# A change to a kernel

A Trainium2 kernel in Tile. Each change is traced through the code before it is run; then its result is given, and at the end why.

## The inputs

From the reference program:

~~~python
D_MODEL = 1024
BATCH = 1
SEQ = 512
DEPTH = 1
CHUNK = 64
CONV_WIDTH = 31
CONV_DIM = D_MODEL
RWKV_DIM = D_MODEL
RWKV_HEAD = 64
RWKV_HEADS = RWKV_DIM // RWKV_HEAD
DECAY_LORA = 64
AAA_LORA = 64
GATE_LORA = 128
D_FF = 4 * D_MODEL
N_BRANCH = 2
RMS_EPS = 1e-6
LN_EPS = 1e-5
GN_EPS = 64e-5
RWKV_COLS = 3 * RWKV_DIM + DECAY_LORA + AAA_LORA + GATE_LORA
IN_COLS = 2 * CONV_DIM + RWKV_COLS + N_BRANCH * D_MODEL
kernel_name = 'hybrid_conformer_rwkv7_adaln_block'
_first_inputs = setup_inputs
_narrow_inputs = setup_inputs
~~~

The reference program's inputs, by name, type and shape:

~~~text
x: float32 [1, 512, 1024]
c: float32 [1, 1024]
w_ada: float32 [1, 1024, 6144]
b_ada: float32 [1, 6144]
g_norm1: float32 [1, 1024]
w_in: float32 [1, 1024, 7424]
conv_w: float32 [1, 31, 1024]
conv_b: float32 [1, 1024]
conv_ln_g: float32 [1, 1024]
conv_ln_b: float32 [1, 1024]
w_conv_pw: float32 [1, 1024, 1024]
b_conv_pw: float32 [1, 1024]
rwkv_mix: float32 [1, 3328]
rwkv_w0: float32 [1, 1024]
rwkv_w2: float32 [1, 64, 1024]
rwkv_a0: float32 [1, 1024]
rwkv_a2: float32 [1, 64, 1024]
rwkv_g2: float32 [1, 128, 1024]
rwkv_k_k: float32 [1, 1024]
rwkv_k_a: float32 [1, 1024]
rwkv_r_k: float32 [1, 16, 64]
rwkv_gn_g: float32 [1, 1024]
rwkv_gn_b: float32 [1, 1024]
w_rwkv_o: float32 [1, 1024, 1024]
w_out: float32 [1, 1024, 1024]
g_norm2: float32 [1, 1024]
w_ff1: float32 [1, 1024, 4096]
w_ff2: float32 [1, 4096, 1024]
g_final: float32 [1024]
~~~

## The kernel

This version passes the check below.

~~~python
from contextlib import ExitStack
import concourse.bass as bass
import concourse.tile as tile
from concourse import mybir
from concourse._compat import with_exitstack
F32 = mybir.dt.float32
F32R = mybir.dt.float32r
AF = mybir.ActivationFunctionType
ALU = mybir.AluOpType
AX = mybir.AxisListType
PSUM = bass.MemoryType.PSUM
P = 128
T = 512
D = 1024
KC = 8
C = 64
NCH = 8
TAPS = 31
PAD = TAPS - 1
KAPPA = 0.6065306597126334
VEC = {}
_n = 0
for _name, _w in (
    ("c", 8), ("b_ada", 48), ("g_norm1", 8), ("conv_b", 8), ("ln_g", 8), ("ln_b", 8), ("b_pw", 8),
    ("mix", 26), ("w0", 8), ("a0", 8), ("k_k", 8), ("k_a", 8), ("r_k", 8), ("gn_g", 8), ("gn_b", 8),
    ("g_norm2", 8), ("g_final", 8), ("conv_w", 8 * TAPS),
):
    VEC[_name] = (_n, _w)
    _n += _w
NVEC = _n
CST = {}
_n = 0
for _name, _w in (("e4", 512), ("ident", 128), ("gmask", 128), ("blk", 128), ("blk32", 32)):
    CST[_name] = (_n, _w)
    _n += _w
NCST = _n
@with_exitstack
def tile_block(ctx: ExitStack, tc: tile.TileContext, xT, vec, cst, x0, w_ada, w_in, w2a2, g2w,
               w_pw, w_o, w_out, w_ff1, w_ff2, out, dbg=None):
    nc = tc.nc
    sb = ctx.enter_context(tc.tile_pool(name="sb", bufs=1))
    pools = {}
    ps = ctx.enter_context(tc.tile_pool(name="ps", bufs=1, space=PSUM))
    dve, act, pool, pe = nc.vector, nc.scalar, nc.gpsimd, nc.tensor
    cnt = [0]
    def nm(s):
        cnt[0] += 1
        return f"{s}{cnt[0]}"
    A2 = {"BK", "Pt", "s4", "X", "tm", "TT", "kk", "co", "w2t"}
    def t2k(shape=(P, T), dt=F32, tag="t2k", bufs=9):
        home = sb if tag == "t2k" else pools["A2" if tag in A2 else "A"]
        return home.tile(list(shape), dt, name=nm(tag), tag=tag, bufs=bufs)
    def b8(dt=F32, shape=(P, 4, T)):
        return sb.tile(list(shape), dt, name=nm("b8"), tag="b8", bufs=4)
    def g8(dt=F32, shape=(P, 4, T)):
        return pools["B"].tile(list(shape), dt, name=nm("g8"), tag="g8", bufs=8)
    def psum(tag, bufs, shape=(P, T)):
        return ps.tile(list(shape), F32, name=nm(tag), tag=tag, bufs=bufs)
    def pmisc(shape=(P, T)):
        return psum("misc", 2, shape)
    vt = sb.tile([P, NVEC], F32, name="vt")
    ct = sb.tile([P, NCST], F32, name="ct")
    def V(name, j=0, w=1):
        o = VEC[name][0] + j
        return vt[:, o:o + w]
    def K(name):
        o, w = CST[name]
        return ct[:, o:o + w]
    ident, gmask, blk, blk32 = (K(n) for n in ("ident", "gmask", "blk", "blk32"))
    ones = sb.tile([P, P], F32, name="ones")
    pool.memset(ones, 1.0)
    cmask = sb.tile([P, T], F32, name="cmask")
    pool.memset(cmask, 1.0)
    pool.memset(cmask.rearrange("p (c t) -> p c t", t=C)[:, :, 0:1], 0.0)
    e4 = K("e4").rearrange("p (q c) -> p q c", c=P)
    cols = sb.tile([P, 136], F32, name="cols")
    ada = cols[:, 0:48]
    mix1 = cols[:, 48:74]
    ka1 = cols[:, 74:82]
    G1 = cols[:, 82:90]
    G2 = cols[:, 90:98]
    eps = cols[:, 98:101]
    csil = cols[:, 104:112]
    for i, e in enumerate((1e-6, 1e-5, 64e-5)):
        pool.memset(eps[:, i:i + 1], e)
    def ada_sum(m, half, pieces, alloc, by_pe=()):
        c0 = m * D + half * 512
        acc = sb.tile([P, 512], F32, name=nm("asum"), tag="asum", bufs=2)
        kc, first, rest = 0, True, []
        for n in pieces:
            wa = alloc(n)
            nc.sync.dma_start(wa, w_ada[kc * P:(kc + n) * P, c0:c0 + 512].rearrange("(k p) c -> p k c", p=P))
            for i in range(n):
                if kc in by_pe:
                    rest.append((wa[:, i, :], csil[:, kc:kc + 1]))
                elif first:
                    dve.tensor_scalar(acc, wa[:, i, :], csil[:, kc:kc + 1], None, ALU.mult)
                    first = False
                else:
                    dve.scalar_tensor_tensor(acc, wa[:, i, :], csil[:, kc:kc + 1], acc, ALU.mult, ALU.add)
                kc += 1
        return rest + [(acc, ones[:, 0:1])]
    def ada_col(m, sums):
        pc = psum("conv", 1, (P, 8))
        for half in range(2):
            for j in range(4):
                o = pc[:, half * 4 + j:half * 4 + j + 1]
                for i, (w, col) in enumerate(sums[half]):
                    pe.matmul(o, w[:, j * P:(j + 1) * P], col, start=i == 0, stop=i == len(sums[half]) - 1)
        dve.tensor_tensor(ada[:, m * 8:m * 8 + 8], pc, V("b_ada", m * 8, 8), ALU.add)
    def ada_part(m, pieces, alloc):
        ada_col(m, [ada_sum(m, half, pieces, alloc) for half in range(2)])
    def rms_sum(src, ssum, kc, eng):
        if kc == 0:
            act.activation(ssum, src, AF.Square)
        else:
            sq = sb.tile([P, T], F32, name=nm("nsq"), tag="nsq", bufs=2)
            act.activation(sq, src, AF.Square)
            eng.tensor_tensor(ssum, ssum, sq, ALU.add)
    def bcast_rows(dst, rows):
        for q in range(4):
            pe.matmul(dst[:, q * P:(q + 1) * P], e4[:, q, :], rows, start=True, stop=True)
    def rms_finish(ssum, ei, ps_alloc=pmisc):
        pq = ps_alloc((P, P))
        ssum = ssum if isinstance(ssum, list) else [ssum]
        for q in range(4):
            for i, sm in enumerate(ssum):
                pe.matmul(pq[32 * q:32 * q + 32, :], ones[:, 0:32], sm[:, q * P:(q + 1) * P], start=i == 0,
                          stop=i == len(ssum) - 1, tile_position=(0, 32 * q))
        rt = sb.tile([P, P], F32, name=nm("nrm"), tag="nrm", bufs=1)
        act.activation(rt, pq, AF.Sqrt, scale=1.0 / D, bias=eps[:, ei:ei + 1])
        dve.reciprocal(rt, rt)
        pr = ps_alloc((P, T))
        bcast_rows(pr, rt)
        return pr
    def pair(al=None):
        t = [(al or b8)(F32R) for _ in range(2)]
        return lambda kc: t[kc // 4][:, kc % 4, :]
    last, last_low = [None], [None]
    def wload(src, r0, c0, keep=None, eng=None):
        raw = (keep or sb).tile([P, KC, P], F32, name=nm("raw"), tag="kraw" if keep else "raw", bufs=4 if keep else 2)
        nc.sync.dma_start(raw, src[r0:r0 + D, c0:c0 + P].rearrange("(k p) c -> p k c", p=P))
        wH = sb.tile([P, KC, P], F32R, name=nm("wH"), tag="wH", bufs=2)
        wL = sb.tile([P, KC, P], F32R, name=nm("wL"), tag="wL", bufs=2)
        act.copy(wH, raw)
        i = (eng or pool).tensor_tensor(wL, raw, wH, ALU.subtract)
        if not eng:
            last_low[0] = i
        return wH, wL, raw
    def wmul(w, aH, aL):
        wH, wL, raw = w
        acc = psum("mm", 2)
        for kc in range(KC):
            pe.matmul(acc, wH[:, kc, :], aH(kc), start=kc == 0, stop=False)
            pe.matmul(acc, wH[:, kc, :], aL(kc), start=False, stop=False)
            last[0] = pe.matmul(acc, wL[:, kc, :], aH(kc), start=False, stop=kc == KC - 1)
        return acc
    def dense(src, r0, c0, aH, aL):
        return wmul(wload(src, r0, c0), aH, aL)
    def after_dense():
        return tc.issue_after(last[0].ins)
    def shift_col(dst, raw, col):
        with tc.issue_after(last_low[0].ins):
            pool.tensor_tensor(raw, raw, col.unsqueeze(2).to_broadcast([P, KC, P]), ALU.mult)
        red = t2k((P, P))
        dve.reduce_sum(red, raw.rearrange("p k c -> p c k"), AX.X)
        with after_dense():
            pe.matmul(dst, red, ones[:, 0:1], start=True, stop=True)
    def w_in_block(c0):
        return dense(w_in, 0, c0, hH, hL)
    def shifted(acc, dst, j):
        act.activation(dst, acc, AF.Copy, scale=mix1[:, j:j + 1])
        dve.scalar_tensor_tensor(dst[:, 1:T], acc[:, 0:T - 1], V("mix", j), dst[:, 1:T], ALU.mult, ALU.add)
    st0 = ExitStack()
    start = st0.enter_context(tc.tile_pool(name="start", bufs=1))
    nc.sync.dma_start(vt, vec)
    xt = [start.tile([P, 4, T], F32, name=nm("xb"), tag="xb", bufs=2) for i in range(2)]
    for i in range(4):
        nc.sync.dma_start(xt[i // 2][:, i % 2 * 2:i % 2 * 2 + 2, :], xT[i * 256:(i + 1) * 256].rearrange("(k p) t -> p k t", p=P))
    act.activation(csil, V("c", 0, 8), AF.Silu)
    x0f = lambda kc: xt[kc // 4][:, kc % 4, :]
    wan = lambda n: start.tile([P, n, 512], F32, name=nm("wa"), tag="wa", bufs=4)
    ssum = t2k()
    for kc in range(KC):
        rms_sum(x0f(kc), ssum, kc, dve)
    a0 = ada_sum(1, 0, (4, 4), wan, (5,))
    nc.sync.dma_start(ct[:, 0:512], cst[:, 0:512])
    pr = rms_finish(ssum, 0)
    rs = t2k()
    act.copy(rs, pr)
    for kc in range(KC):
        pool.tensor_tensor(x0f(kc), x0f(kc), rs, ALU.mult)
    a1 = ada_sum(1, 1, (4, 2, 2), wan, ())
    ada_col(1, [a0, a1])
    dve.scalar_tensor_tensor(G1, ada[:, 8:16], 1.0, V("g_norm1", 0, 8), ALU.add, ALU.mult)
    early = [D, 0, D + P, P]
    ew = [wload(w_in, 0, c0, start, eng) for c0, eng in zip(early[:2], (dve, pool))]
    gal = lambda dt: start.tile([P, 4, T], dt, name=nm("g8"), tag="g8", bufs=4)
    gH, gL = pair(gal), pair(gal)
    for kc in range(KC):
        act.activation(gH(kc), x0f(kc), AF.Copy, scale=G1[:, kc:kc + 1])
        dve.scalar_tensor_tensor(gL(kc), x0f(kc), G1[:, kc:kc + 1], gH(kc), ALU.mult, ALU.subtract)
    dve.tensor_scalar(mix1, V("mix", 0, 26), -1.0, 1.0, ALU.mult, ALU.add)
    dve.tensor_scalar(ka1, V("k_a", 0, 8), -1.0, 1.0, ALU.mult, ALU.add)
    eacc = []
    def early_mul(i):
        ea = start.tile([P, T], F32, name=nm("ea"), tag="ea", bufs=4)
        act.copy(ea, wmul(ew[i], gH, gL))
        eacc.append(ea)
    early_mul(0)
    early_mul(1)
    ew += [wload(w_in, 0, c0, start) for c0 in early[2:]]
    ada_part(0, (4, 4), wan)
    early_mul(2)
    early_mul(3)
    nc.sync.dma_start(ct[:, 512:], cst[:, 512:])
    hH, hL = pair(), pair()
    for kc in range(KC):
        t = t2k()
        dve.tensor_scalar(t, x0f(kc), G1[:, kc:kc + 1], ada[:, kc:kc + 1], ALU.mult, ALU.add)
        act.copy(hH(kc), t)
        dve.tensor_tensor(hL(kc), t, hH(kc), ALU.subtract)
    R0 = 2 * D
    xwa = sb.tile([P, T], F32, name="xwa")
    sgx = sb.tile([P, T], F32, name="sgx")
    shifted(w_in_block(R0 + 3 * D), xwa, 24)
    act.activation(xwa[0:64, :], xwa[0:64, :], AF.Tanh)
    shifted(w_in_block(R0 + 3 * D + P), sgx, 25)
    act.activation(sgx, sgx, AF.Sigmoid)
    pcol = psum("conv", 1, (P, 4))
    for i in range(4):
        shift_col(pcol[:, i:i + 1], ew[i][2], ada[:, 0:8])
    ecol = cols[:, 112:116]
    act.copy(ecol, pcol)
    zs = {}
    for p in range(2):
        act.activation(eacc[2 * p], eacc[2 * p], AF.Sigmoid, bias=ecol[:, 2 * p:2 * p + 1])
        zs[p] = sb.tile([P, PAD + T], F32, name=nm("z"), tag="z", bufs=3)
        pool.memset(zs[p][:, 0:PAD], 0.0)
        dve.scalar_tensor_tensor(zs[p][:, PAD:], eacc[2 * p + 1], ecol[:, 2 * p + 1:2 * p + 2], eacc[2 * p], ALU.add, ALU.mult)
    st0.close()
    csum = sb.tile([P, T], F32, name="csum")
    dram = ctx.enter_context(tc.tile_pool(name="dram", bufs=1, space=bass.MemoryType.DRAM))
    conv_d = [dram.tile([P, T], F32, name=f"conv{j}", tag=f"conv{j}") for j in range(KC)]
    def conv_in(p):
        acc_b = w_in_block(D + p * P)
        sz = t2k(tag="cv", bufs=2)
        act.activation(sz, acc_b, AF.Sigmoid)
        z = sb.tile([P, PAD + T], F32, name=nm("z"), tag="z", bufs=3)
        pool.memset(z[:, 0:PAD], 0.0)
        acc_a = w_in_block(p * P)
        dve.tensor_tensor(z[:, PAD:], acc_a, sz, ALU.mult)
        return z
    def conv_taps(p, z):
        acc = psum("conv", 1)
        w = lambda j: V("conv_w", p * TAPS + j)
        act.activation(acc, z[:, 0:T], AF.Identity, scale=w(0), bias=V("conv_b", p))
        o = csum if p == 0 else t2k(tag="co", bufs=1)
        for j in range(1, TAPS):
            dve.scalar_tensor_tensor(acc if j < TAPS - 1 else o, z[:, j:j + T], w(j), acc, ALU.mult, ALU.add)
        nc.sync.dma_start(conv_d[p], o)
        if p:
            (dve if p == 7 else pool).tensor_tensor(csum, csum, o, ALU.add)
    NB = 2
    yo_d = dram.tile([D, T], F32, name="yo_d")
    def r3(ap):
        return ap.rearrange("p (c t) -> p c t", t=C)
    def atile(tag, shape, bufs=1):
        return pools["A2" if tag in A2 else "A"].tile(list(shape), F32, name=nm(tag), tag=tag, bufs=bufs)
    class Grp:
        pass
    def group_k(g):
        G = Grp()
        blocks = [g * NB + b for b in range(NB)]
        G.k, G.a, G.sg, G.vb = [], [], [], []
        pss = pmisc((P, NB, P))
        for b, p in enumerate(blocks):
            k = t2k(tag="kk", bufs=2)
            shifted(w_in_block(R0 + D + p * P), k, 8 + p)
            G.k.append(k)
            w2t = pools["A2"].tile([P, P], F32, name=nm("w2t"), tag="w2t", bufs=2)
            nc.sync.dma_start(w2t, w2a2[:, p * P:(p + 1) * P])
            with after_dense():
                pw = pmisc()
                pe.matmul(pw, w2t[0:64, :], xwa[0:64, :], start=True, stop=True)
                pa = pmisc()
                pe.matmul(pa, w2t[64:128, :], xwa[64:128, :], start=True, stop=True)
            sg = t2k()
            act.activation(sg, pw, AF.Sigmoid, bias=V("w0", p))
            a = t2k()
            act.activation(a, pa, AF.Sigmoid, bias=V("a0", p))
            G.sg.append(sg)
            G.a.append(a)
        for b, p in enumerate(blocks):
            sq = t2k()
            act.activation(sq, G.k[b], AF.Square, scale=V("k_k", p))
            with after_dense():
                for q in range(4):
                    pe.matmul(pss[32 * q:32 * q + 32, b, :], blk32, sq[:, q * P:(q + 1) * P], start=True, stop=True,
                              tile_position=(0, 32 * q))
        rn = t2k((P, NB, P), tag="rn", bufs=1)
        G.sqrt = act.activation(rn, pss, AF.Sqrt)
        dve.tensor_scalar(rn, rn, 1e-12, None, ALU.max)
        dve.reciprocal(rn, rn)
        G.rn = rn
        return G
    def group_prep(g, G):
        blocks = [g * NB + b for b in range(NB)]
        G.AR = atile("AR", (P, NB, NCH, 2 * C))
        G.UV = atile("UV", (P, NB, NCH, 2, C))
        G.bkT = atile("bkT", (P, NB, NCH, 2, C))
        G.G = atile("G", (P, NB, 2, NCH, P))
        G.PC = atile("PC", (P, NB, NCH), 2)
        Pts, Pis, BKs, kps = [], [], [], []
        for b, p in enumerate(blocks):
            cum = G.sg[b]
            dve.tensor_tensor_scan(cum, cmask, cum, 0.0, ALU.mult, ALU.add)
            Pt = atile("Pt", (P, NCH, C + 1), 2)
            pool.memset(Pt[:, :, 0:1], 1.0)
            with tc.issue_after(G.sqrt.ins):
                act.activation(Pt[:, :, 1:], r3(cum), AF.Exp, scale=-KAPPA)
            pool.tensor_copy(G.PC[:, b, :], Pt[:, :, C])
            Pi = t2k()
            with tc.issue_after(G.sqrt.ins):
                act.activation(Pi, cum, AF.Exp, scale=KAPPA)
            Pts.append(Pt)
            Pis.append(Pi)
        def decay_k(b, p):
            k, a = G.k[b], G.a[b]
            prn = pmisc()
            with after_dense():
                bcast_rows(prn, G.rn[:, b, :])
            kkn = t2k()
            dve.scalar_tensor_tensor(kkn, k, V("k_k", p), prn, ALU.mult, ALU.mult)
            dve.scalar_tensor_tensor(G.AR[:, b, :, 0:C], r3(kkn), -1.0, Pts[b][:, :, 0:C], ALU.mult, ALU.mult)
            BK = atile("BK", (P, NCH, 3 * C), 2)
            pool.tensor_tensor(kkn, kkn, a, ALU.mult)
            dve.tensor_tensor(BK[:, :, C:2 * C], r3(kkn), r3(Pis[b]), ALU.mult)
            act.activation(a, a, AF.Identity, scale=V("k_a", p), bias=ka1[:, p:p + 1])
            kp = t2k()
            pool.tensor_tensor(kp, k, a, ALU.mult)
            dve.tensor_tensor(BK[:, :, 0:C], r3(kp), r3(Pis[b]), ALU.mult)
            act.copy(BK[64:128, :, 2 * C:3 * C], BK[64:128, :, 0:C])
            BKs.append(BK)
            kps.append(kp)
        def load_r(b, p):
            r = t2k()
            shifted(w_in_block(R0 + p * P), r, p)
            return r
        def mul_r(b, p, r):
            dve.tensor_tensor(G.AR[:, b, :, C:2 * C], r3(r), Pts[b][:, :, 1:], ALU.mult)
            dve.scalar_tensor_tensor(r, r, V("r_k", p), kps[b], ALU.mult, ALU.mult)
        def load_v(b, p):
            v = t2k()
            shifted(w_in_block(R0 + 2 * D + p * P), v, 16 + p)
            return v
        def products(b, p, r, v):
            BK = BKs[b]
            for cq in range(2):
                pt = pmisc((P, 4, 2, C))
                for i in range(4):
                    pe.transpose(pt[:, i].rearrange("p e t -> p (e t)"), BK[:, cq * 4 + i, 0:2 * C], ident)
                cs = slice(cq * 4, cq * 4 + 4)
                act.copy(G.bkT[:, b, cs, 0, :], pt[:, :, 0, :])
                act.copy(G.bkT[0:64, b, cs, 1, :], pt[64:128, :, 1, :])
                act.copy(G.bkT[64:128, b, cs, 1, :], pt[0:64, :, 1, :])
            for e in range(2):
                for cq in range(2):
                    pg = pmisc((P, 4, P))
                    for i in range(4):
                        c = cq * 4 + i
                        pe.matmul(pg[:, i, :], BK[64 * e:64 * e + 64, c, C * e:C * e + 2 * C],
                                  G.AR[64 * e:64 * e + 64, b, c, :], start=True, stop=True)
                    dve.tensor_tensor(G.G[:, b, e, cq * 4:cq * 4 + 4, :], pg,
                                      gmask.unsqueeze(1).to_broadcast([P, 4, P]), ALU.mult)
            pb = pmisc()
            pe.matmul(pb, blk, r, start=True, stop=True)
            G.vb.append(t2k(tag="vb", bufs=4))
            dve.tensor_tensor(G.vb[b], pb, v, ALU.mult)
            pv = pmisc((P, 4, 2, C))
            for i in range(4):
                pe.transpose(pv[:, i].rearrange("p e t -> p (e t)"), v[:, i * P:(i + 1) * P], ident)
            for par in range(2):
                for e in range(2):
                    act.copy(G.UV[64 * e:64 * e + 64, b, par::2, e, :], pv[64 * par:64 * par + 64, :, e, :])
        rs, vs = [], []
        rs.append(load_r(0, blocks[0]))
        decay_k(0, blocks[0])
        mul_r(0, blocks[0], rs[0])
        vs.append(load_v(0, blocks[0]))
        decay_k(1, blocks[1])
        rs.append(load_r(1, blocks[1]))
        mul_r(1, blocks[1], rs[1])
        with after_dense():
            products(0, blocks[0], rs[0], vs[0])
        vs.append(load_v(1, blocks[1]))
        with after_dense():
            products(1, blocks[1], rs[1], vs[1])
    def group_solve(G):
        U = NB * NCH
        AD = atile("s4", (P, 2, NB, NCH, 32), 2)
        for q in range(4):
            d, e = q % 2, 1 - q // 2
            for h in range(2):
                act.copy(AD[32 * q:32 * q + 32, h], G.G[32 * q:32 * q + 32, :, e, :, 32 * d:32 * d + 32])
        AT = atile("s4", (P, 32, 32), 2)
        dve.transpose(AT, AD.rearrange("p h b c t -> p t (h b c)"))
        X = atile("X", (P, 32, 16))
        nc.sync.dma_start(X, x0.rearrange("p (t c) -> p t c", c=16))
        tmp = atile("tm", (P, 144))
        for s in range(31):
            n, w = 31 - s, s // 2 + 1
            tv = tmp[:, 0:n * w].rearrange("p (t c) -> p t c", c=w)
            dve.tensor_tensor(tv, AT[:, s + 1:32, s].unsqueeze(2).to_broadcast([P, n, w]),
                              X[:, s, 0:w].unsqueeze(1).to_broadcast([P, n, w]), ALU.mult)
            dve.tensor_tensor(X[:, s + 1:32, 0:w], X[:, s + 1:32, 0:w], tv, ALU.add)
        Xf = atile("s4", (P, 32, 16, 2), 2)
        act.copy(Xf[:, :, :, 0], X)
        dve.stream_shuffle(Xf[:, :, :, 1], X, [(i + 16) % 32 for i in range(32)])
        Xv = Xf.rearrange("p t c h -> p t (c h)")
        T1 = atile("s4", (P, 32, 32), 2)
        dve.transpose(T1.rearrange("p u c -> p c u"), Xv.rearrange("p t c -> p c t"))
        TT = atile("TT", (P, 32, 32))
        G.solved = dve.transpose(TT.rearrange("p u t -> p t u"), Xv)
        for q in range(4):
            d, e = q % 2, 1 - q // 2
            act.copy(G.G[32 * q:32 * q + 32, :, e, :, 32 * d:32 * d + 32],
                     TT[32 * q:32 * q + 32, 0:U, :].rearrange("p (b c) t -> p b c t", b=NB))
        G.T1, G.TT = T1, TT
    def group_solve2(G):
        U = NB * NCH
        T1, TT = G.T1, G.TT
        W = atile("s4", (P, U, 32), 2)
        pw = pmisc((P, U, 32))
        px = pmisc((P, NB, NCH, 32))
        for lo in (0, 64):
            e = 1 - lo // 64
            for u in range(U):
                pe.matmul(pw[lo + 32:lo + 64, u, :], G.G[lo:lo + 32, u // NCH, e, u % NCH, 32:64], T1[lo:lo + 32, u, :],
                          start=True, stop=True, tile_position=(lo, lo + 32))
            act.copy(W[lo + 32:lo + 64], pw[lo + 32:lo + 64])
            for u in range(U):
                pe.matmul(px[lo:lo + 32, u // NCH, u % NCH, :], W[lo + 32:lo + 64, u, :], TT[lo + 32:lo + 64, u, :],
                          start=True, stop=True, tile_position=(lo + 32, lo))
            act.copy(G.G[lo:lo + 32, :, e, :, 32:64], px[lo:lo + 32])
    def group_chain(G):
        Y = atile("Yt", (P, NCH, NB, C))
        S = None
        heads = [(b, e) for b in range(NB) for e in range(2)]
        for c in range(NCH):
            pf = psum("ch", 2, (P, NB, C))
            for b, e in heads:
                lo, ot = 64 * e, 64 * (1 - e)
                if S is not None:
                    pe.matmul(pf[ot:ot + 64, b, :], G.AR[lo:lo + 64, b, c, 0:C], S[lo:lo + 64, b, :],
                              start=True, stop=False)
                pe.matmul(pf[ot:ot + 64, b, :], G.G[lo:lo + 64, b, e, c, 0:C], G.UV[lo:lo + 64, b, c, e, :],
                          start=S is None, stop=True)
            Fs = atile("F", (P, NB, C), 2)
            act.copy(Fs, pf)
            pu = psum("ch", 2, (P, NB, C))
            for b, e in heads:
                ot = 64 * (1 - e)
                pe.matmul(pu[ot:ot + 64, b, :], G.G[ot:ot + 64, b, e, c, 0:C], Fs[ot:ot + 64, b, :],
                          start=True, stop=True)
            act.copy(G.UV[64:128, :, c, 0, :], pu[64:128])
            dve.tensor_copy(G.UV[0:64, :, c, 1, :], pu[0:64])
            if c < NCH - 1:
                pn = psum("ch", 2, (P, NB, C))
                for b, e in heads:
                    lo = 64 * e
                    pe.matmul(pn[lo:lo + 64, b, :], G.bkT[:, b, c, e, :], G.UV[:, b, c, e, :], start=True, stop=True)
                Sn = atile("S", (P, NB, C), 2)
                pcb = G.PC[:, :, c].unsqueeze(2).to_broadcast([P, NB, C])
                if S is None:
                    dve.tensor_tensor(Sn, pn, pcb, ALU.mult)
                else:
                    sp = atile("sp", (P, NB, C))
                    dve.tensor_tensor(sp, pn, S, ALU.add)
                    dve.tensor_tensor(Sn, sp, pcb, ALU.mult)
            if c % 2 == 0:
                py = psum("Y", 1, (P, 2, NB, C))
            for b, e in heads:
                lo = 64 * e
                o = py[lo:lo + 64, c % 2, b, :]
                if S is not None:
                    pe.matmul(o, G.AR[lo:lo + 64, b, c, C:2 * C], S[lo:lo + 64, b, :], start=True, stop=False)
                pe.matmul(o, G.G[:, b, e, c, C:2 * C], G.UV[:, b, c, e, :], start=S is None, stop=True)
            if c % 2 == 1:
                act.copy(Y[:, c - 1:c + 1], py)
            if c < NCH - 1:
                S = Sn
        return Y
    def group_post(g, G, Y, keep=False):
        N = NCH * NB
        Yv = Y.rearrange("p c b i -> p (c b) i")
        st = atile("st", (P, 4, N))
        dve.reduce_sum(st[:, 0, :], Yv, AX.X)
        dve.tensor_scalar(st[:, 0, :], st[:, 0, :], 1.0 / C, None, ALU.mult)
        dve.tensor_tensor(Yv, Yv, st[:, 0, :].unsqueeze(2).to_broadcast([P, N, C]), ALU.subtract)
        sq = atile("sq", (P, N, C))
        act.activation(sq, Yv, AF.Square)
        dve.reduce_sum(st[:, 1, :], sq, AX.X)
        act.activation(st[:, 2, :], st[:, 1, :], AF.Sqrt, scale=1.0 / C, bias=eps[:, 2:3])
        dve.reciprocal(st[:, 3, :], st[:, 2, :])
        dve.tensor_tensor(Yv, Yv, st[:, 3, :].unsqueeze(2).to_broadcast([P, N, C]), ALU.mult)
        for b in range(NB):
            p = g * NB + b
            o = G.vb[b]
            pt = pmisc()
            for c in range(NCH):
                for lo in (0, 64):
                    pe.matmul(pt[lo:lo + 64, c * C:(c + 1) * C], Y[lo:lo + 64, c, b, :], ident[lo:lo + 64, lo:lo + 64],
                              start=True, stop=True)
            dve.scalar_tensor_tensor(o, pt, V("gn_g", p), o, ALU.mult, ALU.add)
            g2t = pools["A"].tile([P, P], F32, name=nm("g2t"), tag="g2t", bufs=2)
            nc.sync.dma_start(g2t, g2w[:, p * P:(p + 1) * P])
            pg = pmisc()
            pe.matmul(pg, g2t, sgx, start=True, stop=True)
            dve.scalar_tensor_tensor(o, o, V("gn_b", p), pg, ALU.add, ALU.mult)
            if g < 3:
                nc.sync.dma_start(yo_d[p * P:(p + 1) * P, :], o)
    stA, stA2 = ExitStack(), ExitStack()
    pools["A"] = stA.enter_context(tc.tile_pool(name="rwkv", bufs=1))
    pools["A2"] = stA2.enter_context(tc.tile_pool(name="rwkv2", bufs=1))
    GT0 = R0 + 3 * D + 2 * P
    gate_d = [dram.tile([P, T], F32, name=f"gate{j}", tag=f"gate{j}") for j in range(16)]
    def gate_in(j):
        t = t2k(tag="cv", bufs=2)
        act.activation(t, w_in_block(GT0 + j * P), AF.Sigmoid)
        nc.sync.dma_start(gate_d[j], t)
    def gate_out(j):
        t = t2k()
        nc.sync.dma_start(t, gate_d[j])
        return t
    def window(items):
        for kind, j in items:
            if kind == "g":
                gate_in(j)
                continue
            zs[j] = conv_in(j)
            with tc.issue_after(G.solved.ins):
                conv_taps(j, zs[j])
    conv_sched = [[2, 3], [4, 5], [6, 7], []]
    gate_sched = [range(0, 3), range(3, 6), range(6, 10), range(10, 16)]
    G = group_k(0)
    group_prep(0, G)
    for g in range(4):
        group_solve(G)
        if g == 0:
            conv_taps(0, zs[0])
            conv_taps(1, zs[1])
        win = [("c", p) for p in conv_sched[g]] + [("g", j) for j in gate_sched[g]]
        window(win[:2])
        with after_dense():
            group_solve2(G)
        if g == 3:
            pm = psum("conv", 1)
            pe.matmul(pm, ones, csum, start=True, stop=True)
            mean = t2k(tag="mean", bufs=1)
            act.activation(mean, pm, AF.Copy, scale=1.0 / D)
            vsum = csum
            ct8 = []
            for j in range(KC):
                ct8.append(t2k())
                nc.sync.dma_start(ct8[j], conv_d[j])
            for j in range(KC):
                t = ct8[j]
                dve.tensor_tensor(t, t, mean, ALU.subtract)
                rms_sum(t, vsum, j, dve)
            plr = rms_finish(vsum, 1, lambda shape: psum("conv", 1, shape))
            stA2.close()
        Y = group_chain(G)
        if g == 3:
            break
        window(win[2:])
        Gn = group_k(g + 1)
        group_prep(g + 1, Gn)
        group_post(g, G, Y)
        G = Gn
    group_post(3, G, Y)
    stC = ExitStack()
    cpool = stC.enter_context(tc.tile_pool(name="convh", bufs=1))
    cal = lambda dt: cpool.tile([P, 4, T], dt, name=nm("c8"), tag="c8", bufs=4)
    cH, cL = pair(cal), pair(cal)
    for j in range(KC):
        t = ct8[j]
        dve.tensor_tensor(t, t, plr, ALU.mult)
        act.activation(t, t, AF.Silu, scale=V("ln_g", j), bias=V("ln_b", j))
        act.copy(cH(j), t)
        dve.tensor_tensor(cL(j), t, cH(j), ALU.subtract)
    adac = lambda n: cpool.tile([P, n, 512], F32, name=nm("adac"), tag="adac", bufs=2)
    window(win[2:])
    for j in range(KC):
        gt = gate_out(j)
        acc = dense(w_pw, 0, j * P, cH, cL)
        dve.scalar_tensor_tensor(gt, acc, V("b_pw", j), gt, ALU.add, ALU.mult)
        nc.sync.dma_start(gate_d[j], gt)
        if j in (0, 2):
            if j == 0:
                sums = []
            sums.append(ada_sum(2, j // 2, (1,) * 8, adac))
        if j == 4:
            with after_dense():
                ada_col(2, sums)
            sums = [ada_sum(4, 0, (1,) * 8, adac)]
    yH, yL = pair(), pair()
    for j in range(KC):
        if j < 6:
            t = t2k()
            nc.sync.dma_start(t, yo_d[j * P:(j + 1) * P, :])
        else:
            t = G.vb[j - 6]
        act.copy(yH(j), t)
        dve.tensor_tensor(yL(j), t, yH(j), ALU.subtract)
    stC.close()
    stA.close()
    pools["B"] = ctx.enter_context(tc.tile_pool(name="late", bufs=1))
    adan = lambda n: pools["B"].tile([P, n, 512], F32, name=nm("adaw"), tag="adaw", bufs=2)
    mH, mL = pair(g8), pair(g8)
    x1t = [pools["B"].tile([P, 4, T], F32, name=nm("x1"), tag="x1", bufs=2) for i in range(2)]
    x1 = lambda j: x1t[j // 4][:, j % 4, :]
    for j in range(KC):
        gt, m1 = gate_out(8 + j), gate_out(j)
        acc = dense(w_o, 0, j * P, yH, yL)
        dve.tensor_tensor(gt, acc, gt, ALU.mult)
        dve.tensor_tensor(gt, gt, m1, ALU.add)
        act.copy(mH(j), gt)
        dve.tensor_tensor(mL(j), gt, mH(j), ALU.subtract)
        if j == 1:
            sums.append(ada_sum(4, 1, (4, 4), adan))
        if j == 3:
            with after_dense():
                ada_col(4, sums)
            dve.scalar_tensor_tensor(G2, ada[:, 32:40], 1.0, V("g_norm2", 0, 8), ALU.add, ALU.mult)
        if j == 4:
            sums = [ada_sum(3, 0, (4, 4), adan)]
        if j in (3, 6):
            i = j // 6
            nc.sync.dma_start(x1t[i], xT[i * 512:(i + 1) * 512].rearrange("(k p) t -> p k t", p=P))
    ssum = t2k()
    gH, gL = pair(g8), pair(g8)
    EARLY = 3
    for j in range(KC):
        acc = dense(w_out, 0, j * P, mH, mL)
        dve.scalar_tensor_tensor(x1(j), acc, ada[:, 16 + j:17 + j], x1(j), ALU.mult, ALU.add)
        act.activation(gH(j), x1(j), AF.Copy, scale=G2[:, j:j + 1])
        dve.scalar_tensor_tensor(gL(j), x1(j), G2[:, j:j + 1], gH(j), ALU.mult, ALU.subtract)
        rms_sum(x1(j), ssum, j, dve)
        if j == 1:
            sums.append(ada_sum(3, 1, (4, 4), adan))
        if j == 3:
            with after_dense():
                ada_col(3, sums)
            pcol = psum("conv", 1, (P, 4))
            for f in range(EARLY):
                raw = pools["B"].tile([P, KC, P], F32, name=nm("kraw"), tag="kraw", bufs=2)
                nc.sync.dma_start(raw, w_ff1[:, f * P:(f + 1) * P].rearrange("(k p) c -> p k c", p=P))
                shift_col(pcol[:, f:f + 1], raw, ada[:, 24:32])
            fcol = cols[:, 116:116 + EARLY]
            act.copy(fcol, pcol[:, 0:EARLY])
    rH, rL = pair(g8), pair(g8)
    def relu2(f, src, bias=None):
        t = t2k()
        if bias is None:
            act.activation(t, src, AF.Relu)
        else:
            act.activation(t, src, AF.Relu, bias=bias)
        dve.tensor_tensor(t, t, t, ALU.mult)
        act.copy(rH(f), t)
        dve.tensor_tensor(rL(f), t, rH(f), ALU.subtract)
    pr = rms_finish(ssum, 0)
    h2H, h2L = pair(), pair()
    for kc in range(KC):
        t = t2k()
        dve.scalar_tensor_tensor(t, x1(kc), G2[:, kc:kc + 1], pr, ALU.mult, ALU.mult)
        act.activation(h2H(kc), t, AF.Identity, bias=ada[:, 24 + kc:25 + kc])
        dve.scalar_tensor_tensor(h2L(kc), t, ada[:, 24 + kc:25 + kc], h2H(kc), ALU.add, ALU.subtract)
    eacc = []
    for f in range(EARLY):
        ea = t2k()
        act.copy(ea, dense(w_ff1, 0, f * P, gH, gL))
        eacc.append(ea)
    for f in range(EARLY):
        dve.tensor_tensor(eacc[f], eacc[f], pr, ALU.mult)
        relu2(f, eacc[f], fcol[:, f:f + 1])
    for g in range(4):
        if g:
            rH, rL = pair(g8), pair(g8)
        for f in range(0 if g else EARLY, 8):
            relu2(f, dense(w_ff1, 0, (g * 8 + f) * P, h2H, h2L))
            if g == 0 and f in (3, 4):
                sums = sums + [ada_sum(5, f - 3, (4, 4), adan)] if f == 4 else [ada_sum(5, 0, (4, 4), adan)]
            if g == 0 and f == 6:
                with after_dense():
                    ada_col(5, sums)
        if g == 0:
            ssum = t2k()
        for j in range(KC):
            acc = dense(w_ff2, g * D, j * P, rH, rL)
            dve.scalar_tensor_tensor(x1(j), acc, ada[:, 40 + j:41 + j], x1(j), ALU.mult, ALU.add)
            if g == 3:
                rms_sum(x1(j), ssum, j, dve)
    pr = rms_finish(ssum, 0)
    for j in range(KC):
        y = t2k()
        dve.scalar_tensor_tensor(y, x1(j), V("g_final", j), pr, ALU.mult, ALU.mult)
        nc.sync.dma_start(out[j * P:(j + 1) * P, :], y)
_INS = ["xT", "vec", "cst", "x0", "w_ada", "w_in", "w2a2", "g2w", "w_pw", "w_o", "w_out", "w_ff1", "w_ff2"]
def _consts():
    import numpy as np
    c = np.zeros((P, NCST), np.float32)
    def put(name, a):
        o, w = CST[name]
        c[:, o:o + w] = a
    i = np.arange(P)
    put("ident", np.eye(P, dtype=np.float32))
    s, t = (i % 64)[:, None], (i % 64)[None, :]
    put("gmask", np.where((i < 64)[None, :], t > s, t >= s))
    put("blk", (i // 64)[:, None] == (i // 64)[None, :])
    put("blk32", (i // 64)[:, None] == (np.arange(32) // 16)[None, :])
    q = np.arange(4)
    put("e4", (i[:, None, None] == 32 * q[None, :, None] + 16 * (i // 64)[None, None, :]).reshape(P, 512))
    tt, cc = np.arange(32)[None, :, None], np.arange(16)[None, None, :]
    return c, (tt == 2 * cc + (i % 32 // 16)[:, None, None]).reshape(P, 512).astype(np.float32)
def _layout(inputs):
    import numpy as np
    def col(a):
        return np.asarray(a).reshape(-1, P).T
    I = {k: np.asarray(v) for k, v in inputs.items()}
    parts = {
        "c": col(I["c"]), "b_ada": col(I["b_ada"]), "g_norm1": col(I["g_norm1"]), "conv_b": col(I["conv_b"]),
        "ln_g": col(I["conv_ln_g"]), "ln_b": col(I["conv_ln_b"]), "b_pw": col(I["b_conv_pw"]),
        "mix": col(I["rwkv_mix"]), "w0": col(I["rwkv_w0"]), "a0": col(I["rwkv_a0"]), "k_k": col(I["rwkv_k_k"]),
        "k_a": col(I["rwkv_k_a"]), "r_k": col(I["rwkv_r_k"]), "gn_g": col(I["rwkv_gn_g"]), "gn_b": col(I["rwkv_gn_b"]),
        "g_norm2": col(I["g_norm2"]), "g_final": col(I["g_final"]),
        "conv_w": I["conv_w"].reshape(TAPS, 8, P).transpose(2, 1, 0).reshape(P, 8 * TAPS),
    }
    return {
        "xT": I["x"][0].T, "vec": np.concatenate([parts[n] for n in VEC], axis=1), "cst": _consts()[0], "x0": _consts()[1],
        "w_ada": I["w_ada"][0], "w_in": I["w_in"][0],
        "w2a2": np.concatenate([I["rwkv_w2"][0], I["rwkv_a2"][0]], axis=0), "g2w": I["rwkv_g2"][0],
        "w_pw": I["w_conv_pw"][0], "w_o": I["w_rwkv_o"][0], "w_out": I["w_out"][0],
        "w_ff1": I["w_ff1"][0], "w_ff2": I["w_ff2"][0],
    }
def kernel(**inputs):
    import numpy as np
    import concourse.bacc as bacc
    from concourse.bass_utils import run_bass_kernel_spmd
    nc = bacc.Bacc("TRN2", target_bir_lowering=False, num_devices=1)
    laid = _layout(inputs)
    arrays, args = {}, []
    for name in _INS:
        a = np.ascontiguousarray(laid[name])
        arrays[f"in_{name}_dram"] = a
        args.append(nc.dram_tensor(f"in_{name}_dram", a.shape, mybir.dt.from_np(a.dtype), kind="ExternalInput").ap())
    args.append(nc.dram_tensor("out_0_dram", (D, T), F32, kind="ExternalOutput").ap())
    with tile.TileContext(nc) as tc:
        tile_block(tc, *args)
    r = run_bass_kernel_spmd(nc, [arrays], core_ids=[0])
    return np.ascontiguousarray(r.results[0]["out_0_dram"].T)[None]
~~~

## The check

Each version is built for the chip and then run in the instruction-level simulator with its race detector on. The run must end, and the outputs must be finite and agree with the reference within bounds. A version can fail by a data race, a semaphore race, a deadlock, NaN or inf, wrong values, a read of memory that it has not written, or a refusal by the build. The simulator fills memory that was never written with NaN and refuses most reads of bytes that still belong to an earlier tile. Tile gives a tile its slot at its first write; tiles of one tag take their slots in the order in which the code first writes them, while other ready work may be reordered; a deadlock over slots is found when the kernel is built. The race detector takes semaphore waits and drains, with what follows from them, as order. Queue order serves between TensorE's matmuls and transposes, except in the row-tile case below; on another engine it does not order a compute instruction's write after an earlier compute instruction's read, whatever the distance. It also counts as data races, when nothing orders them, two engines on one PSUM bank and 32-partition quadrant, reads included; two matmuls from different row tiles of one tiling mode into one bank and quadrant; and two Pool instructions in which different Q7 cores both read or both write the same 16 partitions, the cores being counted from each operand's start partition. A wait on an engine's compute instruction covers its earlier compute instructions. Most reads of SBUF or PSUM bytes last written under another tensor's name are refused, padding included.

## Change 1, to the kernel above

~~~diff
--- before.py
+++ after.py
@@ -262,7 +262,8 @@
         if p:
             (dve if p == 7 else pool).tensor_tensor(csum, csum, o, ALU.add)
     NB = 2
-    yo_d = dram.tile([D, T], F32, name="yo_d")
+    yo_d = [dram.tile([P, T], F32, name=f"yo{j}", tag=f"yo{j}") for j in range(KC)]
+    vb_d = [dram.tile([P, T], F32, name=f"vb{j}", tag=f"vb{j}") for j in range(KC)]
     def r3(ap):
         return ap.rearrange("p (c t) -> p c t", t=C)
     def atile(tag, shape, bufs=1):
@@ -375,8 +376,9 @@
                                       gmask.unsqueeze(1).to_broadcast([P, 4, P]), ALU.mult)
             pb = pmisc()
             pe.matmul(pb, blk, r, start=True, stop=True)
-            G.vb.append(t2k(tag="vb", bufs=4))
-            dve.tensor_tensor(G.vb[b], pb, v, ALU.mult)
+            vb = t2k()
+            dve.tensor_tensor(vb, pb, v, ALU.mult)
+            nc.sync.dma_start(vb_d[g * NB + b], vb)
             pv = pmisc((P, 4, 2, C))
             for i in range(4):
                 pe.transpose(pv[:, i].rearrange("p e t -> p (e t)"), v[:, i * P:(i + 1) * P], ident)
@@ -444,7 +446,7 @@
                           start=True, stop=True, tile_position=(lo + 32, lo))
             act.copy(G.G[lo:lo + 32, :, e, :, 32:64], px[lo:lo + 32])
     def group_chain(G):
-        Y = atile("Yt", (P, NCH, NB, C))
+        Y = atile("Yt", (P, NCH // 2, NB, 2, C))
         S = None
         heads = [(b, e) for b in range(NB) for e in range(2)]
         for c in range(NCH):
@@ -478,22 +480,24 @@
                     sp = atile("sp", (P, NB, C))
                     dve.tensor_tensor(sp, pn, S, ALU.add)
                     dve.tensor_tensor(Sn, sp, pcb, ALU.mult)
-            if c % 2 == 0:
-                py = psum("Y", 1, (P, 2, NB, C))
-            for b, e in heads:
-                lo = 64 * e
-                o = py[lo:lo + 64, c % 2, b, :]
-                if S is not None:
-                    pe.matmul(o, G.AR[lo:lo + 64, b, c, C:2 * C], S[lo:lo + 64, b, :], start=True, stop=False)
-                pe.matmul(o, G.G[:, b, e, c, C:2 * C], G.UV[:, b, c, e, :], start=S is None, stop=True)
             if c % 2 == 1:
-                act.copy(Y[:, c - 1:c + 1], py)
+                py = psum("Y", 1, (P, NB, 2, C))
+                for b in range(NB):
+                    for cc in (c - 1, c):
+                        o = py[64 * (cc % 2):64 * (cc % 2) + 64, b]
+                        if cc:
+                            pe.matmul(o, G.AR[:, b, cc, C:2 * C], Sd[cc % 3][:, b], start=True, stop=False)
+                        for e in range(2):
+                            pe.matmul(o[:, e, :], G.G[:, b, e, cc, C:2 * C], G.UV[:, b, cc, e, :], start=not cc, stop=not cc or e == 1)
+                act.copy(Y[:, c // 2], py)
             if c < NCH - 1:
                 S = Sn
+                for e in range(2):
+                    act.copy(Sd[(c + 1) % 3][64 * e:64 * e + 64, :, e, :], S[64 * e:64 * e + 64])
         return Y
     def group_post(g, G, Y, keep=False):
         N = NCH * NB
-        Yv = Y.rearrange("p c b i -> p (c b) i")
+        Yv = Y.rearrange("p c b e i -> p (c b e) i")
         st = atile("st", (P, 4, N))
         dve.reduce_sum(st[:, 0, :], Yv, AX.X)
         dve.tensor_scalar(st[:, 0, :], st[:, 0, :], 1.0 / C, None, ALU.mult)
@@ -506,12 +510,12 @@
         dve.tensor_tensor(Yv, Yv, st[:, 3, :].unsqueeze(2).to_broadcast([P, N, C]), ALU.mult)
         for b in range(NB):
             p = g * NB + b
-            o = G.vb[b]
+            o = t2k(tag="vb", bufs=2)
+            nc.sync.dma_start(o, vb_d[p])
+            G.vb.append(o)
             pt = pmisc()
-            for c in range(NCH):
-                for lo in (0, 64):
-                    pe.matmul(pt[lo:lo + 64, c * C:(c + 1) * C], Y[lo:lo + 64, c, b, :], ident[lo:lo + 64, lo:lo + 64],
-                              start=True, stop=True)
+            for c in range(NCH // 2):
+                pe.transpose(pt[:, c * P:(c + 1) * P], Y[:, c, b].rearrange("p e i -> p (e i)"), ident)
             dve.scalar_tensor_tensor(o, pt, V("gn_g", p), o, ALU.mult, ALU.add)
             g2t = pools["A"].tile([P, P], F32, name=nm("g2t"), tag="g2t", bufs=2)
             nc.sync.dma_start(g2t, g2w[:, p * P:(p + 1) * P])
@@ -519,7 +523,7 @@
             pe.matmul(pg, g2t, sgx, start=True, stop=True)
             dve.scalar_tensor_tensor(o, o, V("gn_b", p), pg, ALU.add, ALU.mult)
             if g < 3:
-                nc.sync.dma_start(yo_d[p * P:(p + 1) * P, :], o)
+                nc.sync.dma_start(yo_d[p], o)
     stA, stA2 = ExitStack(), ExitStack()
     pools["A"] = stA.enter_context(tc.tile_pool(name="rwkv", bufs=1))
     pools["A2"] = stA2.enter_context(tc.tile_pool(name="rwkv2", bufs=1))
@@ -543,6 +547,9 @@
                 conv_taps(j, zs[j])
     conv_sched = [[2, 3], [4, 5], [6, 7], []]
     gate_sched = [range(0, 3), range(3, 6), range(6, 10), range(10, 16)]
+    Sd = [pools["A"].tile([P, NB, 2, C], F32, name=f"Sd{i}") for i in range(3)]
+    for t in Sd:
+        pool.memset(t, 0.0)
     G = group_k(0)
     group_prep(0, G)
     for g in range(4):
@@ -608,7 +615,7 @@
     for j in range(KC):
         if j < 6:
             t = t2k()
-            nc.sync.dma_start(t, yo_d[j * P:(j + 1) * P, :])
+            nc.sync.dma_start(t, yo_d[j])
         else:
             t = G.vb[j - 6]
         act.copy(yH(j), t)
~~~

### Trace

1. Hunks in order.
- H1: `yo_d` becomes eight DRAM tiles [128,512]; eight new `vb_d` tiles.
- H2: `products` writes `vb` into a `t2k` slot (9 bufs) and stores it to `vb_d[g*NB+b]`.
- H3: `Y` becomes (P,4,2,2,64), 4096 B as before.
- H4: the Y matmuls run on odd `c` into `py` (P,2,2,64), tag "Y", one bank; they read `Sd[cc%3]`; ScalarE fills `Sd[(c+1)%3]`.
- H5: `Yv` regrouped.
- H6: `o` (tag "vb", 2 bufs) loaded from `vb_d[p]`; four PE transposes replace 16 identity matmuls.
- H7, H9: `yo_d[p]` store, `yo_d[j]` load.
- H8: three `Sd` tiles (P,2,2,64) fp32 in pool A, zeroed by Pool.

2. Meaning of the old Y. `G.G[:, b, e, c, C:2C]` is lhsT [128 × 64 time columns], rhs is `UV[:, b, c, e, :]` [128 × 64 values]. The output had time on partitions, placed at 64e, plus `AR[lo:lo+64, b, c, C:2C]` against `S[lo:lo+64, b, :]`.

3. New Y matmul. `o = py[64*(cc%2):+64, b]` is [64 time, 2, 64]. lhsT `AR[:, b, cc, C:2C]` is [128 × 64]; rhs `Sd[..][:, b]` is [128, 2, 64]. Column block e sums over all 128 partitions of AR times `Sd[:, b, e, :]`. The copy `Sd[..][64e:64e+64, :, e, :] <- S[64e:64e+64]` ([64,2,64] on both sides) fills only the diagonal blocks. The off-diagonal blocks are zero from `pool.memset(t, 0.0)` and are never rewritten. So block e equals the old per-head term.

4. Ring indices. At the end of trip c (c<7), `S = Sn` is the state entering chunk c+1, stored in `Sd[(c+1)%3]`.
- c=0 writes Sd[1].
- c=1 reads cc=0 (none), cc=1 Sd[1]; then writes Sd[2] (state 2).
- c=2 writes Sd[0] (state 3).
- c=3 reads cc=2 Sd[2], cc=3 Sd[0]; writes Sd[1] (state 4).
- c=4 writes Sd[2] (state 5). c=5 reads Sd[1], Sd[2]; writes Sd[0] (state 6).
- c=6 writes Sd[1] (state 7). c=7 reads Sd[0], Sd[1].
Every read meets the right state. The next group rewrites Sd[1] at c=0 before its first read. All accesses are on named tiles, so Tile orders the ScalarE writes against the PE reads.

5. Written-bits in the "Y" bank. The Trainium skill (PSUM — Partial Sum Buffer) says a first matmul clears the bits of the whole bank on the quadrants it writes, and a later one without the flag adds where set and overwrites where clear.
- cc≥1, b=0: the Sd matmul starts, clears quadrants 0-1 or 2-3, and writes columns 0:128. e=0 adds at 0:64, e=1 adds at 64:128.
- The two cc values use different partition halves, so they do not clear each other.
- b=1 starts after b=0 on that half is complete; the clear drops bits, not data.
- cc=0: both matmuls have `start=True, stop=True` on disjoint columns, nothing accumulates.
- For cc≥1, e=0 has `stop=False` and e=1 has `stop=True`; the region 0:64 gets no stop of its own. That page says the last flag has no effect on hardware. The group ends with a stop before ScalarE reads.

6. Row tiles in "Y". All new matmuls contract over 128 partitions from partition 0, M=64, output at 0 or 64. One row tile, so queue order serves between them. `act.copy(Y[:, c//2], py)` reads all 128 partitions × 256 columns, each written by b∈{0,1}, cc parity∈{0,1}. The single "Y" slot is released by that copy before trip c+2 writes it.

7. Delay of chunk c-1's product. `UV[:, b, c-1]` is completed in trip c-1 and `G.G`, `G.AR` columns C:2C are not altered in the chain. Reading them one trip later gives the same bytes.

8. Post. `Yv` has 4·2·2 = 16 groups, equal to `N = 16`; each is one (time, head) row of 64 values, the same norm as before. `Y[:, c, b]` as [128, (e i)] transposes to partitions (e i), columns (parity, t), placed at `c*128`. Column c·128 + parity·64 + t is time (2c+parity)·64 + t. Partition 64e+i is channel order, matching the old `pt`. The transposes are fp32, 128×128, into one bank at disjoint columns, in the form `pe.transpose(out, in, ident)` with SBUF input.

9. Space in pool A. "vb" falls from 4×2048 to 2×2048 B, −4096 B. Sd adds 3×1024 = 3072 B, each under its own name. Net −1024 B per partition. PSUM "Y" is 1024 B in one bank as before.

10. Can the extra `t2k` tile deadlock the nine slots? Live tiles across `group_k` and `group_prep`:
- group_k: sg0, a0, sg1, a1, with sq0, sq1 freed after their matmuls.
- Pi0, Pi1 are written, after which sg0, sg1 free: a0, a1, Pi0, Pi1.
- r0; kkn0, kp0; decay 0 frees a0, Pi0, kkn0; mul_r frees kp0. Left: a1, Pi1, r0.
- v0; kkn1, kp1, r1: at most 7. After mul_r: r0, v0, r1.
- vb0 is at most fourth; it frees on its DMA.
No `t2k` tile is held from before: `ssum`, `rs`, `t`, `red` of the start phase are consumed, and `ct8` comes only at g=3, after `group_prep(3)`. `ct8` needs eight slots; vb0, vb1 depend on nothing at g=3's later code, so they free. In code order the count stays at or below nine.

11. Tag "vb" with two slots. `group_post(g)` writes o for b=0,1; for g<3 each frees after `dma_start(yo_d[p], o)`. `group_post(3)` takes both slots after group 2's stores and holds them until `t = G.vb[j-6]`. For data and slots, its loads wait only for work that comes earlier in code. `G.vb` now holds exactly the two `o` tiles, indices 0 and 1.

12. DRAM round trips. `vb_d[p]` is written whole in `group_prep(g)` (closure `g` is the argument, so p = 2g+b) and read in `group_post(g)`. The Trainium skill (DMA: Bandwidth & Descriptors) warns that one queue does not order two DMAs; here both name the same pool tile, so Tile places the completion wait. `yo_d[0..5]` are written for g<3 and read for j<6. `yo_d[6]`, `yo_d[7]` are never touched; the Trainium skill does not say how unused tiles are treated, and no instruction reads them.

13. Pool memsets of Sd: three separate tiles, all 128 partitions from 0, so each core keeps its own 16 partitions. Pool A is open at that point and closes at `stA.close()`, after the last chain.

14. Weighing. No fault follows from the printed lines. The riskiest new access is the accumulation of `o[:, e, :]` onto part of the wider Sd matmul's output, closed by `start=True` on that matmul and the block order in step 5, with zeros from `pool.memset(t, 0.0)`. Next is slot pressure on `t2k`, bounded in step 10. The forecast is a pass.

Verdict before the run: it passes the check (chance of passing: 80 in 100).

### Result

The version passed the check.

## Why change 1 passed

A near version failed with a data race:

~~~text
PsumBankConflict: PSUM bank conflict (core 0): PE WRITE(Y209_1428) and the earlier PE WRITE(Y209_1428) both use PSUM bank 7, partitions 64-95, and nothing orders them: the earlier instruction is PE instruction #674 and engine PE is only synchronized with PE instructions through #668. PSUM collision: two Tensor Engine matmuls from different row tiles (stationary operands at SBUF partitions 64 and 0, tiling mode 64x64) write the same PSUM bank quadrant (partitions 64-127 and 64-127) without ordering. The PE array runs different row tiles of one tiling mode concurrently; on trn2 this is NRT error 1004 (PSUM_COLLISION) at 4 or more fp32 columns per matmul and silently wrong sums at 1-2 columns.
[cut]
~~~

From that version to this one:

~~~diff
--- before.py
+++ after.py
@@ -473,5 +473,5 @@
                     lo = 64 * e
                     pe.matmul(pn[lo:lo + 64, b, :], G.bkT[:, b, c, e, :], G.UV[:, b, c, e, :], start=True, stop=True)
-                Sn = atile("S", (P, NB, C), 3)
+                Sn = atile("S", (P, NB, C), 2)
                 pcb = G.PC[:, :, c].unsqueeze(2).to_broadcast([P, NB, C])
                 if S is None:
@@ -483,15 +483,16 @@
             if c % 2 == 1:
                 py = psum("Y", 1, (P, NB, 2, C))
-                for b, e in heads:
-                    lo = 64 * e
-                    for cc, Sc in ((c - 1, Sp), (c, S)):
-                        o = py[64 * (cc % 2):64 * (cc % 2) + 64, b, e, :]
-                        if Sc is not None:
-                            pe.matmul(o, G.AR[lo:lo + 64, b, cc, C:2 * C], Sc[lo:lo + 64, b, :], start=True, stop=False)
-                        pe.matmul(o, G.G[:, b, e, cc, C:2 * C], G.UV[:, b, cc, e, :], start=Sc is None, stop=True)
+                for b in range(NB):
+                    for cc in (c - 1, c):
+                        o = py[64 * (cc % 2):64 * (cc % 2) + 64, b]
+                        if cc:
+                            pe.matmul(o, G.AR[:, b, cc, C:2 * C], Sd[cc % 3][:, b], start=True, stop=False)
+                        for e in range(2):
+                            pe.matmul(o[:, e, :], G.G[:, b, e, cc, C:2 * C], G.UV[:, b, cc, e, :], start=not cc, stop=not cc or e == 1)
                 act.copy(Y[:, c // 2], py)
-            Sp = S
             if c < NCH - 1:
                 S = Sn
+                for e in range(2):
+                    act.copy(Sd[(c + 1) % 3][64 * e:64 * e + 64, :, e, :], S[64 * e:64 * e + 64])
         return Y
     def group_post(g, G, Y, keep=False):
@@ -547,4 +548,7 @@
     conv_sched = [[2, 3], [4, 5], [6, 7], []]
     gate_sched = [range(0, 3), range(3, 6), range(6, 10), range(10, 16)]
+    Sd = [pools["A"].tile([P, NB, 2, C], F32, name=f"Sd{i}") for i in range(3)]
+    for t in Sd:
+        pool.memset(t, 0.0)
     G = group_k(0)
     group_prep(0, G)
~~~

The most fragile place is the single PSUM bank of tag "Y", now laid out as `(P, NB, 2, C)` with the partition half chosen by `cc % 2` instead of by head.

In the near version the state term was `G.AR[lo:lo + 64, b, cc, C:2 * C]` with `lo = 64 * e`, so heads e=0 and e=1 had stationary operands at SBUF partitions 0 and 64. Both wrote `py[64 * (cc % 2):64 * (cc % 2) + 64, b, e, :]`. That fits the message: operands at 64 and 0, mode 64x64, partitions 64-127 of `Y209_1428`, likely cc=1 at c=1.

The rule comes from the check and the message, and the Trainium skill (PSUM — Partial Sum Buffer) agrees: different row tiles of one tiling mode may not write one bank and quadrant unordered, and queue order does not cover them.

This version uses `G.AR[:, b, cc, C:2 * C]` against `Sd[cc % 3][:, b]`, contracting over all 128 partitions from partition 0, so every "Y" matmul is in one row tile. `pool.memset(t, 0.0)` keeps the off-diagonal blocks of `Sd` zero, so the heads do not mix.

The original kernel had the same `AR[lo:lo + 64]` operands but wrote `py[lo:lo + 64, c % 2, b, :]`, so each row tile had its own quadrants. The chip was not run.

The trace in hindsight. Step 6 decided it: all new "Y" matmuls contract over 128 partitions from partition 0, one row tile. Steps 3 to 5 closed the values.

Step 10, "v0; kkn1, kp1, r1: at most 7", holds as a bound: a1, Pi1, r0, v0, kkn1, kp1 and r1 are seven even if none of them is freed. It is loose in code order, because a1, Pi1 and kkn1 have their last reads in `decay_k(1, blocks[1])` before `load_r(1, blocks[1])`. The step omits the `ct8` tiles of g=3 being held past `group_post(3)`, 8 of 9 slots.

Step 12 left the untouched `yo_d[6]` and `yo_d[7]` open; the build accepted them. The run also settles, for the simulator only, step 5's `stop=False` on e=0.

To carry over. When a change moves matmul outputs to other partitions of a shared PSUM tile, list each matmul's stationary start partition against the quadrants it writes. Two different 64-row tiles of one tiling mode writing one bank and quadrant are not protected by queue order alone.
